# A change to a kernel

A Trainium2 kernel in raw Bass. Each change is traced through the code before it is run; then its result is given, and at the end why.

## The inputs

From the reference program:

~~~python
D_MODEL = 1024
BATCH = 1
SEQ = 512
DEPTH = 1
GRID_W = 64
CTX_LEN = 256
FNET_DIM = 512
FNET_GROUPS = 4
FNET_GROUP_DIM = FNET_DIM // FNET_GROUPS
HG_DIM = 512
HG_HEADS = 4
HG_HEAD_DIM = HG_DIM // HG_HEADS
HG_CHUNK = 16
D_FF = 2816
CONV_K = 3
N_MOD = 6
EPS = 1e-6
OFF_FNET = 0
OFF_Q = OFF_FNET + FNET_DIM
OFF_FF = OFF_Q + HG_DIM
OFF_FB = OFF_FF + HG_DIM
OFF_I = OFF_FB + HG_DIM
OFF_G = OFF_I + HG_DIM
OFF_GA = OFF_G + HG_DIM
OFF_GB = OFF_GA + D_MODEL
IN_DIM = OFF_GB + D_MODEL
DEPTH_2 = 2
N_MIXERS = 2
RET_HEADS = 4
RET_QK_DIM = D_MODEL // RET_HEADS
RET_V_DIM = 2 * D_MODEL // RET_HEADS
RET_CHUNK = 128
DECAY_EXP_FWD = 5.0
DECAY_EXP_BWD = 5.5
ROPE_BASE = 10000.0
CONV_WIDTH = 3
FFN_HIDDEN = -(-8 * D_MODEL // (3 * 256)) * 256
N_RET_LAYERS = (DEPTH_2 + N_MIXERS - 1) // N_MIXERS
N_CONV_LAYERS = DEPTH_2 // N_MIXERS
_drawn_inputs = setup_inputs
def setup_inputs(seed=0):
    out = dict(first_inputs(seed))
    for name, value in second_inputs(seed + 1).items():
        if name != "x":
            out[name + "_2"] = value
    return out
def setup_inputs(seed=0):
    import zlib
    import numpy as np
    out = dict(_drawn_inputs(seed))
    spreads = {}
    factors = {'ctx': 8.0,
     'c_ctx': 8.0,
     'hg_lb': 8.0,
     'hg_onorm_g': 4.394,
     'ffn_conv_b': 8.0,
     'norm_mix_2': 3.888,
     'norm_ffn_2': 6.544,
     'final_norm_2': 2.698}
    for name, (base, spread) in spreads.items():
        noise = np.random.default_rng([zlib.crc32(name.encode()), seed]).standard_normal(out[name].shape)
        drawn = base * np.exp(spread * noise) if base else spread * noise
        out[name] = jnp.asarray(drawn.astype(out[name].dtype))
    for name, factor in factors.items():
        out[name] = (out[name] * factor).astype(out[name].dtype)
    return out
~~~

## The kernel

This version passes the check below. Parts that the changes do not touch are left out, as marked.

~~~python
from contextlib import ExitStack
import numpy as np
import concourse.bass as bass
from concourse import mybir
F32 = mybir.dt.float32
F32R = mybir.dt.float32r
I32 = mybir.dt.int32
ALU = mybir.AluOpType
ACT = mybir.ActivationFunctionType
P = 128
D = 1024
KT = D // P
L, LC = 512, 256
# ... lines 14 to 17 left out
HT = FF // P
# ... lines 19 to 35 left out
B_DOWN = B_UP + 2 * HT
B_RET = B_DOWN + HT
B_SW0 = B_RET + 16 * HEADS
# ... lines 39 to 60 left out
MERGED = [("gate", 5, 0), ("gate", 5, 1), ("join", 0), ("gate", 6, 0), ("join", 1), ("gate", 6, 1), ("join", 2),
          ("gate", 7, 0), ("join", 3), ("gate", 7, 1), ("join", 4), ("join", 5), ("join", 6), ("join", 7)]
# ... lines 63 to 67 left out
def ends(lo, hi):
    return [m for m in range(18) if lo < KT * (m + 1) <= hi]
HALF = [slice(0, L // 2), slice(L // 2, L)]
class Block:
    def __init__(self, at, i=None, per=0):
        self.at, self.i, self.per = at, i, per
    def plus(self, n):
        return Block(self.at + n, self.i, self.per)
    def count(self, n=0):
        return self.at + n if self.i is None else self.i * self.per + (self.at + n)
    def loads(self):
        first = 16 * (self.at // RAW + 1)
        return first if self.i is None else self.i * (16 * self.per // RAW) + first
def program(nc, wstream, ada_kn, ada_nk, x_in, ctx1_in, ctx2_in, cols_in, crow_in, ident_in, masks_in,
            dft1_in, dft2_in, rope_in, dec_in, out):
    with ExitStack() as ctx:
# ... lines 84 to 92 left out
        def sb(name, shape, dt=F32, at=None):
            nbytes = 4 * int(np.prod(shape[1:]))
            return nc.alloc_sbuf_tensor_at(name, shape, dt, offset=region(nbytes) if at is None else at)
# ... lines 96 to 98 left out
        res = sb("res", [P, KT, L])
        KB = 1024
        r_hx = region(32 * KB)
        hx_hi = sb("hx_hi", [P, KT, L], F32R, r_hx)
        hx_lo = sb("hx_lo", [P, KT, L], F32R, r_hx + 16 * KB)
# ... lines 104 to 108 left out
        r_hc = region(16 * KB)
# ... lines 110 to 120 left out
        ada = sb("ada", [P, 128])
        ada_c = sb("ada_c", [P, 16])
        mod_a = sb("mod_a", [P, 2, KT])
# ... lines 124 to 127 left out
        hc_hi = sb("hc_hi", [P, KT, LC], F32R, r_hc)
        hc_lo = sb("hc_lo", [P, KT, LC], F32R, r_hc + 8 * KB)
        sq = [sb(f"sq{s}", [P, L], F32, r_scr + 2 * KB * s) for s in range(2)]
        std = sb("std", [P, L], F32, r_scr + 4 * KB)
        rstd = sb("rstd", [P, L], F32, r_scr + 6 * KB)
        tnorm = [sb(f"tnorm{s}", [P, L], F32, r_scr + (8 + 2 * s) * KB) for s in range(2)]
        c_sq, c_std, c_rstd = [], [], []
        for n, at in ((1, r_arena + 72 * KB), (2, r_hx + 16 * KB)):
# ... lines 136 to 143 stand in the diff
        ada_rows = sb("ada_rows", [2, 2 * D], F32, r_hc)
        ctx_t = sb("ctx_t", [P, KT, LC], F32, r_arena + 64 * KB)
        r_q, r_k, r_f, r_x, r_v = (r_arena + 16 * KB * n for n in range(5))
        hq = sb("hq", [P, LT, 2, HEADS, P], F32, r_q)
        hk = sb("hk", [P, LT, 2, HEADS, P], F32, r_k)
# ... lines 149 to 169 left out
        ut = sb("ut", [P, HEADS, L], F32, r_hc)
        gs = sb("gs", [P, HEADS, L], F32, r_hc + 8 * KB)
# ... lines 172 to 177 left out
        gate_at = [[r_f + 2 * KB, r_v + 8 * KB], [r_f + 6 * KB, r_v + 10 * KB], [r_f + 10 * KB, r_f + 14 * KB],
                   [r_v + 12 * KB, r_v + 14 * KB]] + [[r_hc + 4 * n * KB, r_hc + (4 * n + 2) * KB] for n in range(4)]
        gate = [[sb(f"gate{u}_{kind}", [P, L], F32, gate_at[u][kind]) for kind in range(2)] for u in range(KT)]
# ... lines 181 to 183 left out
        hid_hi = sb("hid_hi", [P, HT, L], F32R, r_hc)
        hid_lo = sb("hid_lo", [P, HT, L], F32R, r_hc + 44 * KB)
        sgate = [sb(f"sgate{s}", [P, L], F32, r_hc + (88 + 2 * s) * KB) for s in range(2)]
        hidden = [sb(f"hidden{s}", [P, L], F32, r_hc + (92 + 2 * s) * KB) for s in range(2)]
# ... lines 188 to 213 left out
        out_tok = sb("out_tok", [P, LT, D], F32, r_hx)
# ... lines 215 to 217 left out
        bank = [ctx.enter_context(nc.psum_tensor(f"bank{n}", [P, L], F32)) for n in range(8)]
        bx, by = bank[0:2], bank[2:4]
        bn = bank[5]
        bw = bank[6:8]
# ... lines 222 to 229 left out
        x_free, y_free = sem("x_free"), sem("y_free")
# ... lines 231 to 260 left out
        hid_l = sem("hid_l")
        ctx2_landed, rope_landed, dec_landed = sem("ctx2_landed"), sem("rope_landed"), sem("dec_landed")
# ... lines 263 to 278 left out
        class Norm:
            def __init__(self, sems, scratch, past=(), last=0):
                (self.sq_ready, self.summed, self.mm, self.root, self.rec, self.scaled, self.hi, self.lo) = sems
# ... lines 282 to 286 left out
        def norm_sems(name):
            return [sem(f"{name}_{n}") for n in ("sq", "summed", "mm", "root", "rec", "scaled", "hi", "lo")]
        shared = norm_sems("norm")
        last_halved = (0, 2, 1, 2, 1, 2, 0)
        n1x, n2, nmx, nffn0, nmix1, nffn1, nf2 = (
# ... lines 292 to 294 left out
        f_in, f_summed, f_mm, f_rooted, f_rec, f_done = (
            sem(f"norm_f_{n}") for n in ("sq", "summed", "mm", "root", "rec", "lo"))
        nf1 = Norm((f_in, f_summed, f_mm, f_rooted, f_rec, None, None, f_done), (f_sq, f_std, f_root, f_rstd))
        def split_hi(act, b):
            nb = b.plus(AHEAD)
            if nb.at >= N_BLOCKS:
                return
            act.wait_ge(raw_ready[nb.at % RAW], nb.loads())
            if nb.at >= RING:
                act.wait_ge(block_done, nb.count(1 - RING))
            nc.scalar.activation(w_hi[nb.at % RING][:], w_raw[nb.at % RAW][:], ACT.Copy).then_inc(hi_ready, 1)
        def split_lo(dve, b):
            nb = b.plus(AHEAD)
            if nb.at >= N_BLOCKS:
                return
            dve.wait_ge(hi_ready, nb.count(1))
            nc.vector.tensor_tensor(w_lo[nb.at % RING][:], w_raw[nb.at % RAW][:],
                                    w_hi[nb.at % RING][:].bitcast(F32), ALU.subtract).then_inc(lo_ready, 1)
# ... lines 313 to 352 left out
        def square(act, nm, j, src, n=L, scale=None):
            if j >= 3:
                act.wait_ge(nm.summed, nm.sums + j - 2)
            nc.scalar.activation((nm.std if j == 0 else nm.sq[j % 2])[:, :n], src[:, j, :], ACT.Square,
                                 scale=1.0 if scale is None else scale[:, j:j + 1]).then_inc(nm.sq_ready, 1)
        def add_square(dve, nm, j, n=L):
            if 1 <= j < KT - 1:
                dve.wait_ge(nm.sq_ready, nm.squares + j + 1)
                if j >= 2:
                    dve.wait_ge(nm.summed, nm.sums + j - 1)
                nc.vector.tensor_tensor(nm.std[:, :n], nm.std[:, :n], nm.sq[j % 2][:, :n], ALU.add)\
                    .then_inc(nm.summed, 1)
        def norm_pe(pe, nm, n, dst_bank):
            pe.wait_ge(nm.summed, nm.sums + KT - 2)
            nc.tensor.matmul(dst_bank[:, :n], ones[:], nm.std[:, :n], start=True, stop=False)
            pe.wait_ge(nm.sq_ready, nm.squares + KT)
            nc.tensor.matmul(dst_bank[:, :n], ones[:], nm.sq[(KT - 1) % 2][:, :n], start=False, stop=True)\
                .then_inc(nm.mm, 1)
        def half_sums_pe(pe, nm, h):
            cut = HALF[h]
            pe.wait_ge(nm.summed, nm.sums + KT - 2 + (h if nm.last == 2 else 0))
            nc.tensor.matmul(bn[:, cut], ones[:], nm.std[:, cut], start=True, stop=False)
            pe.wait_ge(nm.sq_ready, nm.squares + KT + nm.last * h)
            nc.tensor.matmul(bn[:, cut], ones[:], nm.sq[(KT - 1) % 2][:, cut], start=False, stop=True).then_inc(nm.mm, 1)
        def last_tiles_pe(pe, nm, tiles, both=0, sums_at=3):
            firsts = []
            def step(at, n, h):
                take, second, terms = tiles[at]
                b, t, hi, lo = terms[n]
# ... lines 382 to 387 left out
                return three((dst, second)[h][:, HALF[h]], [(wh, wl, hi[:, HALF[h]], lo[:, HALF[h]])],
# ... lines 389 to 407 left out
        def first_tiles_pe(pe, nm, jobs, beside=lambda k: None):
            def step(job, k, h):
                b, dst, ends = job
                wh, wl = wtile(b, k)
                ins = three(dst[:, HALF[h]], [(wh, wl, hx_hi[:, k, HALF[h]], hx_lo[:, k, HALF[h]])], k == 0, k == KT - 1)
                if ends and h == 1 and k == KT - 1:
                    ins.then_inc(block_done, 1)
            for b, _, _ in jobs[:2]:
                pe.wait_ge(lo_ready, b.count(1))
            for k in range(2):
                pe.wait_ge(nm.lo, nm.tiles + k + 1)
                for job in jobs[:2]:
                    step(job, k, 0)
            pe.wait_ge(lo_ready, jobs[2][0].count(1))
            for k in range(2):
                step(jobs[2], k, 0)
            for h in range(2):
                for k in range(2 if h == 0 else 0, KT):
# ... lines 426 to 434 stand in the diff
                                     scale=1.0 if scale is None else scale[:, j:j + 1]).then_inc(nm.sq_ready, 1)
            def root(h):
                act.wait_ge(nm.mm, nm.once + h + 1)
                nc.scalar.activation(nm.std[:, HALF[h]], bn[:, HALF[h]], ACT.Sqrt, scale=1.0 / D, bias=eps[:])\
                    .then_inc(nm.root, 1)
            def hi(j, h):
                act.wait_ge(nm.scaled, nm.tiles + KT * h + j + 1)
                nc.scalar.activation(hx_hi[:, j, HALF[h]], tnorm[j % 2][:, HALF[h]], ACT.Identity, bias=shift(j))\
# ... lines 443 to 472 stand in the diff
            return nc.vector.scalar_tensor_tensor(out=res[:, j, HALF[h]], in0=src[:, HALF[h]], scalar=gate,
                                                  in1=res[:, j, HALF[h]], op0=ALU.mult, op1=ALU.add)
        def half_square(dve, nm, h):
            dve.wait_ge(nm.sq_ready, nm.squares + KT - 1 + 2 * h)
# ... lines 477 to 488 stand in the diff
                nc.vector.reciprocal(nm.rstd[:, HALF[h]], nm.std[:, HALF[h]]).then_inc(nm.rec, 1)
                dve.wait_ge(nm.rec, nm.once + h + 1)
            def scaled(j, h):
                if j >= 2:
                    dve.wait_ge(nm.lo, nm.tiles + KT * h + j - 1)
                nc.vector.scalar_tensor_tensor(out=tnorm[j % 2][:, HALF[h]], in0=res[:, j, HALF[h]], scalar=gain(j),
                                               in1=nm.rstd[:, HALF[h]], op0=ALU.mult, op1=ALU.mult).then_inc(nm.scaled, 1)
            def lo(j, h):
                dve.wait_ge(nm.scaled, nm.tiles + KT * h + j + 1)
                dve.wait_ge(nm.hi, nm.tiles + KT * h + j + 1)
                nc.vector.scalar_tensor_tensor(out=hx_lo[:, j, HALF[h]], in0=tnorm[j % 2][:, HALF[h]], scalar=shift(j),
                                               in1=hx_hi[:, j, HALF[h]].bitcast(F32), op0=ALU.add, op1=ALU.subtract)\
                    .then_inc(nm.lo, 1)
            rec(0)
            scaled(0, 0)
            scaled(1, 0)
# ... lines 505 to 529 stand in the diff
                    lo(j - 1, 1)
            lo(KT - 1, 1)
            split_lo(dve, Block(first_block))
            dve.wait_ge(nm.lo, nm.tiles + 2 * KT)
        def norm_root(act, nm, n, src_bank, eps=eps_col):
            act.wait_ge(nm.mm, nm.once + 1)
            nc.scalar.activation(nm.rooted[:, :n], src_bank[:, :n], ACT.Sqrt, scale=1.0 / D,
                                 bias=eps[:]).then_inc(nm.root, 1)
        def norm_hi(act, nm, n, shift, dst, js=range(KT)):
            for j in js:
                act.wait_ge(nm.scaled, nm.tiles + j + 1)
                nc.scalar.activation(dst[:, j, :], tnorm[j % 2][:, :n], ACT.Identity, bias=shift(j)).then_inc(nm.hi, 1)
        def norm_rec(dve, nm, n=L):
            dve.wait_ge(nm.root, nm.once + 1)
            nc.vector.reciprocal(nm.rstd[:, :n], nm.rooted[:, :n]).then_inc(nm.rec, 1)
        def norm_lo(dve, nm, src, n, gain, shift, dst_hi, dst_lo, js=range(KT)):
            dve.wait_ge(nm.rec, nm.once + 1)
            def rest(j):
                dve.wait_ge(nm.scaled, nm.tiles + j + 1)
                dve.wait_ge(nm.hi, nm.tiles + j + 1)
                nc.vector.scalar_tensor_tensor(out=dst_lo[:, j, :], in0=tnorm[j % 2][:, :n], scalar=shift(j),
                                               in1=dst_hi[:, j, :].bitcast(F32), op0=ALU.add,
                                               op1=ALU.subtract).then_inc(nm.lo, 1)
            for j in js:
                if j >= 2:
                    dve.wait_ge(nm.lo, nm.tiles + j - 1)
                nc.vector.scalar_tensor_tensor(out=tnorm[j % 2][:, :n], in0=src[:, j, :], scalar=gain(j),
                                               in1=nm.rstd[:, :n], op0=ALU.mult, op1=ALU.mult).then_inc(nm.scaled, 1)
# ... lines 558 to 561 left out
        def rms_dve(dve, nm, gain):
            norm_rec(dve, nm)
            dve.wait_ge(nm.rec, nm.once + 1)
            for j in range(KT):
                nc.vector.scalar_tensor_tensor(out=res[:, j, :], in0=res[:, j, :], scalar=gain(j), in1=nm.rstd[:],
# ... lines 567 to 601 left out
        JX = {"gates": 0, "q": 8, "merge": 20, "up": 36, "ret": 80, "sw0": 80 + 10 * HEADS - 2}
# ... lines 603 to 605 left out
        JY = {"gates": 0, "merge": 8, "out": 24, "down": 32, "ret": 40,
              "sw0": 40 + 16 * HEADS}
# ... lines 608 to 628 left out
        def gate_block(i, n):
            b0, _, _, ob, _ = head_blocks(i)
            return Block(b0 + ob + (4 if i is None and n < 2 else 8) + n, i, 16)
        def value_block(i, n):
            b0, _, _, ob, _ = head_blocks(i)
# ... lines 634 to 636 left out
        def take_x(pe, job, i=None, per=0):
            if job >= 2:
                pe.wait_ge(x_free, before(job - 1, i, per))
            return bx[job % 2]
        def take_y(pe, job, i=None, per=0):
            if job >= 2:
                pe.wait_ge(y_free, before(job - 1, i, per))
            return by[job % 2]
# ... lines 645 to 649 left out
        def _(sp):
# ... lines 651 to 653 left out
            def x_load(n):
                tiles = slice(3 * n, min(3 * n + 3, KT))
                sp.dma_start(res[:, tiles, :], x_in[:, tiles, :]).then_inc(x_landed[n], 16)
# ... lines 657 to 692 left out
            for t, scaled, count in ((0, act_scaled, 1), (2, dve_scaled, 1), (1, act_scaled, 2), (3, dve_scaled, 2)):
                sp.wait_ge(scaled, count)
# ... lines 695 to 698 left out
        def hidden_down_pe(pe, first_block, job0, hid_ready, ready0, nm, beside, inside=none):
            for ct, tiles in down_jobs(first_block):
                if nm is not None and ct == KT - 1:
                    last_tiles_pe(pe, nm, [(lambda: take_y(pe, job0 + KT - 1), bw[1], [(b, t, hid_hi[:, k, :], hid_lo[:, k, :]) for b, t, k in tiles])],
                                  HT - 2 * KT)
                    continue
                dst = take_y(pe, job0 + ct)
# ... lines 706 to 716 left out
                if tiles[-1][1] != KT - 1:
                    ins.then_inc(down_done[first_block], 1)
                beside(ct)
        down_done = {B_DOWN: sem("down_done0"), B_SD0: sem("down_done1"), B_SD1: sem("down_done2")}
        def pair_pe(pe, nm, pair, ends=True, beside=none):
            for b, _ in pair:
                pe.wait_ge(lo_ready, b.count(1))
            for k in range(KT):
                beside(k)
# ... lines 726 to 733 left out
            for k in range(KT):
                wh, wl = wtile(b, k)
                ins = three(dst[:], [(wh, wl, hx_hi[:, k, :], hx_lo[:, k, :])], k == 0, k == KT - 1)
            ins.then_inc(block_done, 1)
        def swiglu_pe(pe, first_block, jx, jy, nm):
# ... lines 739 to 745 stand in the diff
                    for kind in range(2):
                        block_pe(pe, *job(i, u, kind))
        def square_pe(pe, first_block, jy, m_hi_, m_lo_, ready, nm):
            for j in range(KT - 2):
                b = Block(first_block + j)
                dst = take_y(pe, jy + j)
# ... lines 752 to 758 left out
            last_tiles_pe(pe, nm, [(lambda j=j: take_y(pe, jy + j), bw[j % 2], [(Block(first_block + j), k, m_hi_[:, k, :], m_lo_[:, k, :])
                                                                    for k in range(KT)]) for j in (KT - 2, KT - 1)])
        def values_pe(pe, b0, dsts, i=None, per=0):
            for n in range(4):
                b = Block(b0 + n, i, per)
# ... lines 764 to 774 left out
        ada_banks = [bw[0], bw[1], by[0], by[1]]
        third_gate = bw[0]
        six = [bx[0], bx[1], by[0], by[1], bw[0], bw[1]]
        @block.tensor
        def _(pe):
# ... lines 780 to 787 left out
            def ada0_turn(half):
                pe.wait_ge(ada0_rows, 2 * half + 2)
                for a in range(8):
                    ins = nc.tensor.transpose(bw[half][:, 2 * a:2 * a + 2], ada_rows[:, (8 * half + a) * P:(8 * half + a + 1) * P],
# ... lines 792 to 803 left out
            def gate_ctx(n, b):
                dc = take_y(pe, JY["gates"] + n)
# ... lines 806 to 829 left out
            pe.wait_ge(y_free, JY["merge"])
# ... lines 831 to 952 left out
            for g in range(HEADS):
                if g >= 2:
                    pe.wait_ge(ya_l, g - 1)
                for n, (t, cs, at, width) in enumerate(FOLDED):
                    ins = nc.tensor.matmul(bw[g % 2][:, at * P:(at + width) * P], pq[:, t, g, cs * P:(cs + 1) * P],
# ... lines 958 to 960 left out
            for n, (what, u, *kind) in enumerate(MERGED):
                b = Block(B_MERGE + n)
                if what == "gate":
                    block_pe(pe, b, take_x(pe, JX["merge"] + 2 * u + kind[0]))
# ... lines 965 to 968 left out
                for br, (yh, yl) in enumerate(((ya_hi, ya_lo), (yb_hi, yb_lo))):
                    dst = take_y(pe, JY["merge"] + 2 * u + br)
# ... lines 971 to 977 left out
            first_tiles_pe(pe, n2, [(*up_job(None, 0), True), (*up_job(None, 1), True), (Block(B_UP + 2), by[0], True)])
            block_pe(pe, Block(B_UP + 3), by[1])
# ... lines 980 to 982 left out
            def context_pe(job):
                if job == 5:
                    norm_pe(pe, nmc, LC, bank[4])
            hidden_down_pe(pe, B_DOWN, JY["down"], hid_l, 2, nmx, context_pe)
            def wo_pe(b0, jy, i, ready, nm=None):
                for n in range(4):
                    b = Block(b0 + n, i, 16)
                    pe.wait_ge(lo_ready, b.count(1))
                    if nm is not None and n == 3:
                        last_tiles_pe(pe, nm, [(lambda u=u: take_y(pe, jy + 6 + u), bw[u],
# ... lines 993 to 995 left out
                    for u in range(2):
                        dst = take_y(pe, jy + 2 * n + u, i, 16)
# ... lines 998 to 1003 left out
            def head_pe(i):
                b0, jx, jy, ob, oy = head_blocks(i)
                def context_keys(n):
                    b = Block(b0 + n, i, 16)
# ... lines 1008 to 1011 left out
                        wh, wl = wtile(b, k)
                        ins = three(dc[:, :LC], [(wh, wl, hc_hi[:, k, :], hc_lo[:, k, :])], k == 0, k == KT - 1)
                    ins.then_inc(block_done, 1)
                def context_sums(_):
# ... lines 1016 to 1022 stand in the diff
                    dst = take_y(pe, jy + n, i, 16) if n < 2 else bw[n - 2]
                    pe.wait_ge(lo_ready, b.count(1))
                    for k in range(KT):
                        wh, wl = wtile(b, k)
# ... lines 1027 to 1035 left out
                def gate_pe(n, dst, parts=(range(KT),), beside=none):
                    b = gate_block(i, n)
                    pe.wait_ge(lo_ready, b.count(1))
                    for part in parts:
# ... lines 1040 to 1044 left out
                        else:
                            beside(k)
# ... lines 1047 to 1051 left out
                if i is None:
                    pe.wait_ge(nf1.root, 1)
                    for n in range(2):
                        gate_pe(n, early_banks[n])
                else:
                    wo_pe(b0 + 4, jy + 2, i, lambda k: before(k, i, HEADS))
                pe.wait_ge(x_free, before(jx + 2, i, 10))
                if i is None:
                    pe.wait_ge(y_free, before(jy + oy + 2, i, 16))
# ... lines 1061 to 1064 left out
                else:
                    pe.wait_ge(y_free, before(jy + oy + 2, i, 16))
                pe.wait_ge(rot_l, per_head(i, 4, 4))
                for s, dst in enumerate(score_banks(i)):
                    if s in (2, 3):
                        pe.wait_ge(rv_l, per_head(i, KEYS, s - 1))
                    if s >= 4:
                        pe.wait_ge(y_free, before(jy + oy + s - 1, i, 16))
# ... lines 1073 to 1119 left out
            pe.wait_ge(nf2.summed, nf2.sums + KT - 2)
# ... lines 1121 to 1129 left out
        def swiglu_act(act, w, first_block, jx, jy, ada0_at):
            def two_tiles(i):
                for u in range(2):
# ... lines 1133 to 1143 left out
                    act.wait_ge(y_free, before(jy + u + 1, i, 2))
# ... lines 1145 to 1149 left out
        def square_act(act, first_block, job0, nm, beside=none):
            for j in range(KT - 1):
# ... lines 1152 to 1154 left out
                if j >= 1:
                    act.wait_ge(y_free, job0 + j)
                    square(act, nm, j - 1, res)
        def down_act(act, first_block, job0, norms, ada_of, beside, halved=True):
            ends = [tiles[-1][0].at - first_block for _, tiles in down_jobs(first_block)]
            for n in range(HT + 1):
# ... lines 1161 to 1163 left out
                for j in range(KT - 1 if halved else KT):
                    if ends[j] == n - 1:
                        act.wait_ge(y_free, job0 + j + 1)
# ... lines 1167 to 1175 left out
        def _(act):
# ... lines 1177 to 1212 left out
            for n in range(8):
# ... lines 1214 to 1222 left out
                nc.scalar.activation(sig[n % 2][:, L:], by[n % 2][:, :LC], ACT.Sigmoid).then_inc(y_free, 1)
# ... lines 1224 to 1226 left out
                act.wait_ge(y_free, JY["gates"] + n + 1)
# ... lines 1228 to 1249 left out
            for g in range(4):
                act.wait_ge(kc_turned, g + 1)
                nc.scalar.activation(kd_c[:, g // 2, 2 * (g % 2):2 * (g % 2) + 2, :, :].rearrange("p h t n -> p (h t n)"),
                                     bw[g % 2][:], ACT.Copy).then_inc(kd_ready, 1)
# ... lines 1254 to 1257 left out
            def dense_out(m):
# ... lines 1259 to 1264 left out
                else:
                    u, kind = divmod(m - 2 * HEADS, 2)
                    nc.scalar.activation(gate[u][kind][:], src[:], ACT.Sigmoid).then_inc(x_free, 1)
# ... lines 1268 to 1305 left out
            def readout(c):
# ... lines 1307 to 1311 left out
                nc.scalar.activation(sq[c % 2][:], bw[c % 2][:], ACT.Square).then_inc(osq_ready, 1)
            def channels(n):
                act.wait_ge(pq_mm, n + 1)
                nc.scalar.activation(pq[:, n // 2, 2 * (n % 2):2 * (n % 2) + 2, :].rearrange("p g n -> p (g n)"),
                                     by[n % 2][:], ACT.Copy).then_inc(pq_ready, 1)
# ... lines 1317 to 1333 left out
            split_hi(act, Block(B_FNET + 17))
# ... lines 1335 to 1344 left out
            for g in range(HEADS):
                act.wait_ge(ya_mm, g + 1)
                nc.scalar.activation(in_order(ya_hi, g), by_phase(bw[g % 2]), ACT.Copy).then_inc(ya_h, 1)
            for n, (what, u, *kind) in enumerate(MERGED):
                b = Block(B_MERGE + n)
                split_hi(act, b)
                ada_load(act, 17 + n)
                if what == "gate":
                    act.wait_ge(block_done, b.count(1))
                    nc.scalar.activation(gate[u][kind[0]][:], bx[kind[0]][:], ACT.Sigmoid).then_inc(x_free, 1)
# ... lines 1355 to 1359 left out
            transition_act(act, n2, JY["out"], lambda j: ada[:, 8 + j:9 + j], B_UP)
            act.wait_ge(n2.lo, n2.tiles + 2 * KT)
            def conv_in(i, s, at, banks=bx):
                for k in range(2):
                    b = Block(B_UP + 2 * (at + s) + k, i, 4)
                    if i is not None or s or k:
                        split_hi(act, b)
# ... lines 1367 to 1385 left out
            conv_in(0, 1, 0, by)
# ... lines 1387 to 1397 left out
            def context_act(job):
                if job == 0:
                    act.wait_ge(hid_l, 2 + HT)
                    act.dma_start(ctx2_t[:], ctx2_in).then_inc(ctx2_landed, 16)
                if job == 4:
# ... lines 1403 to 1409 stand in the diff
            down_act(act, B_DOWN, JY["down"], [(nmx, fcol), (nf1, None)], lambda n: ada_load(act, 33 + n) if n < 16 else None, context_act)
            transition_act(act, nmx, JY["down"], lambda j: ada[:, 32 + j:33 + j], B_RET, eps2_col, fcol, nf1)
            act.wait_ge(block_done, B_RET)
            act.dma_start(rope[:], rope_in).then_inc(rope_landed, 16)
            norm_hi(act, nmc, LC, lambda j: ada_c[:, j:j + 1], hc_hi)
            act.wait_ge(nmc.lo, nmc.tiles + KT)
            norm_root(act, nf1, L, bank[4])
            def head_act(i):
                b0, jx, jy, ob, oy = head_blocks(i)
# ... lines 1419 to 1421 left out
                else:
                    act.wait_ge(y_free, before(jy, i, 16))
# ... lines 1424 to 1429 left out
                for n in range(4):
                    b = Block(b0 + n, i, 16)
                    if n >= 1:
                        split_hi(act, b)
# ... lines 1434 to 1440 left out
                else:
                    for n in range(4):
                        split_hi(act, Block(b0 + 4 + n, i, 16))
# ... lines 1444 to 1458 left out
                if i is None:
                    for n in range(2):
                        split_hi(act, gate_block(i, n))
# ... lines 1462 to 1464 left out
                for n in range(4):
                    split_hi(act, value_block(i, n))
# ... lines 1467 to 1471 left out
                for first, n in enumerate(gates_between(i)):
                    split_hi(act, gate_block(i, n))
                    ada_load(act, at + 1, i, 8)
                    at += 1
                    if first == 0:
                        for s in range(KEYS):
                            act.wait_ge(y_free, before(jy + oy + 3 + s, i, 16))
# ... lines 1479 to 1487 left out
                if isinstance(i, int):
                    for n in range(1, 4):
                        split_hi(act, gate_block(i, n))
# ... lines 1491 to 1496 left out
                    split_hi(act, gate_block(i, 3).plus(1))
                    gated_hi(HEADS - 1)
                else:
                    split_hi(act, gate_block(i, 3).plus(1))
                    head_root()
                    for e in range(HEADS):
                        gated_hi(e)
            head_act(None)
# ... lines 1505 to 1516 stand in the diff
            down_act(act, B_SD0, JY["sd0"], [(nmix1, None)], lambda n: ada_load(act, 125 + n) if n < 3 else None, none)
            transition_act(act, nmix1, JY["sd0"], lambda j: ada[:, 80 + j:81 + j], B_CIN)
            act.wait_ge(block_done, B_CIN)
            for i in range(2):
                for u in range(4):
                    for kind in range(2):
                        b = Block(B_CIN + 3 * u + kind, i, 12)
                        if i or u or kind:
                            split_hi(act, b)
                        act.wait_ge(block_done, b.count(1))
                        nc.scalar.activation((cb if kind == 0 else cc)[u % 2][:], bx[kind][:], ACT.Copy)\
                            .then_inc(x_free, 1)
                    b = Block(B_CIN + 3 * u + 2, i, 12)
                    split_hi(act, b)
# ... lines 1531 to 1534 left out
            transition_act(act, nffn1, JY["cout"], lambda j: ada[:, 104 + j:105 + j], B_SW1)
# ... lines 1536 to 1538 left out
            def out_act(j):
# ... lines 1540 to 1543 left out
                nc.scalar.activation(gained[j % 2][:], res[:, j, :], ACT.Copy, scale=col("final2", j)).then_inc(gain_ready, 1)
                act.wait_ge(turned_out, j + 1)
                nc.scalar.activation(out_tok[:, :, j * P:(j + 1) * P], bw[j % 2][:].rearrange("p (t n) -> p t n", t=LT),
# ... lines 1547 to 1555 left out
        def swiglu_dve(dve, w, first_block, jy, ada_at):
            def two_tiles(i):
                for u in range(2):
                    b = Block(first_block + 2 * u, i, 4)
                    if u or not isinstance(i, int):
                        split_lo(dve, b)
                    if ada_at is not None:
                        ada_reduce(dve, ada_at + 2 * u, ROW_C2, i, 4)
                    split_lo(dve, b.plus(1))
# ... lines 1565 to 1567 left out
                    dve.wait_ge(x_free, before((JX["sw0"] if w == 0 else JX["sw1"]) + u + 1, i, 2))
                    nc.vector.tensor_tensor(sw[u][:], sw[u][:], by[(jy + u) % 2][:], ALU.mult).then_inc(y_free, 1)
                    dve.wait_ge(y_free, before(jy + u + 1, i, 2))
# ... lines 1571 to 1578 left out
        def down_dve(dve, first_block, job0, gate, norms, ada_of, beside=none):
            jobs = list(down_jobs(first_block))
            inside = 0
            halved = norms[0] is not nf2
            for n in range(HT):
                if n < HT - 1 or not halved:
                    split_lo(dve, Block(first_block + n))
                ada_of(n)
                for ct, tiles in jobs:
                    if tiles[-1][0].at == first_block + n:
# ... lines 1589 to 1593 left out
                        if tiles[-1][1] == KT - 1:
                            dve.wait_ge(block_done, first_block + n + 1)
                        else:
                            inside += 1
                            dve.wait_ge(down_done[first_block], inside)
                        nc.vector.scalar_tensor_tensor(out=res[:, ct, :], in0=by[(job0 + ct) % 2][:], scalar=gate(ct),
                                                       in1=res[:, ct, :], op0=ALU.mult, op1=ALU.add)\
                            .then_inc(y_free, 1)
# ... lines 1602 to 1604 left out
        def square_dve(dve, first_block, job0, gate, nm, beside=none):
            for j in range(KT - 2):
                split_lo(dve, Block(first_block + j))
                beside(j)
                dve.wait_ge(block_done, first_block + j + 1)
                nc.vector.scalar_tensor_tensor(out=res[:, j, :], in0=by[(job0 + j) % 2][:], scalar=gate(j),
                                               in1=res[:, j, :], op0=ALU.mult, op1=ALU.add).then_inc(y_free, 1)
# ... lines 1612 to 1621 left out
        def _(dve):
# ... lines 1623 to 1742 left out
            for n, (c, d) in enumerate(UPDATES):
# ... lines 1744 to 1755 left out
                for h in range(HEADS):
                    ins = nc.vector.scalar_tensor_tensor(out=new[:, h, :], in0=old[:, h, :],
                                                         scalar=ttot[:, c, HEADS * (1 - d) + h:HEADS * (1 - d) + h + 1],
                                                         in1=by[n % 2][:, h * P:(h + 1) * P], op0=ALU.mult, op1=ALU.add)
                ins.then_inc(upd_done, 1)
            for m in ends(BEHIND_UPDATES - 2 * each, BEHIND_UPDATES):
                split_lo(dve, Block(B_FNET + m + 1))
            dve.wait_ge(o_mm, LT)
            for c in range(LT):
                if c == 2:
                    split_lo(dve, Block(B_FNET + 17))
# ... lines 1767 to 1780 left out
            for g in range(HEADS):
                dve.wait_ge(ya_h, g + 1)
                nc.vector.tensor_tensor(in_order(ya_lo, g), by_phase(bw[g % 2]), in_order(ya_hi, g).bitcast(F32),
                                        ALU.subtract).then_inc(ya_l, 1)
            for n, (what, u, *kind) in enumerate(MERGED):
                b = Block(B_MERGE + n)
                split_lo(dve, b)
                ada_reduce(dve, 16 + n, ROW_C)
                if what == "gate":
# ... lines 1790 to 1792 left out
                for kind in range(2):
                    nc.vector.tensor_tensor(gate[u][kind][:], gate[u][kind][:], by[kind][:], ALU.mult).then_inc(y_free, 1)
                dve.wait_ge(y_free, JY["merge"] + 2 * u + 2)
                nc.vector.tensor_tensor(mt[u % 2][:], gate[u][0][:], gate[u][1][:], ALU.add).then_inc(m_f, 1)
# ... lines 1797 to 1801 left out
            def modulation(at, gain_at, count, v=0, src=None):
                s = ada if src is None else src
                nc.vector.scalar_tensor_tensor(out=mod_a[:, v, :], in0=s[:, at:at + 8], scalar=1.0,
# ... lines 1805 to 1808 left out
            square_dve(dve, B_OUT, JY["out"], lambda j: ada[:, j:j + 1], n2,
                       lambda j: ada_reduce(dve, 30 + j, ROW_C) if j < 2 else None)
            dve.wait_ge(ada_cols, 32)
            transition_dve(dve, n2, lambda j: dve.wait_ge(block_done, B_OUT + j + 1),
                           lambda j: ada[:, 0 + j:1 + j], lambda j: mod_a[:, 0, j:j + 1],
                           lambda j: ada[:, 8 + j:9 + j], B_UP)
# ... lines 1815 to 1823 left out
                        nc.vector.scalar_tensor_tensor(
                            out=grid, in0=zpad[s][k][:, t // 3:t // 3 + ROWS, t % 3:t % 3 + GRID],
                            scalar=cols[:, bass.ds(cw, 1)], in1=grid, op0=ALU.mult, op1=ALU.add).then_inc(tap_done, 1)
            dve.wait_ge(lo_ready, B_DOWN + AHEAD)
            def context_dve(job):
# ... lines 1829 to 1835 stand in the diff
                    nc.vector.tensor_tensor(mod_a[:, 0, :], mod_a[:, 0, :], col("final1", 0, KT), ALU.mult)\
                        .then_inc(mod_ready, 1)
                    modulation(8, COLS["mix"], 6, 1, ada_c)
            down_dve(dve, B_DOWN, JY["down"], lambda j: ada[:, 24 + j:25 + j], (nmx, nf1),
                     lambda n: ada_reduce(dve, 32 + n, ROW_C2, row_c=ROW_CTX2) if n < 16 else None, context_dve)
            transition_dve(dve, nmx, lambda j: dve.wait_ge(block_done, B_DOWN + HT), lambda j: ada[:, 24 + j:25 + j],
                           lambda j: mod_a[:, 0, j:j + 1], lambda j: ada[:, 32 + j:33 + j], B_RET,
                           lambda j: dve.wait_ge(nf1.mm, 1) if j == 6 else None)
            norm_lo(dve, nmc, ctx2_t, LC, lambda j: mod_a[:, 1, j:j + 1], lambda j: ada_c[:, j:j + 1], hc_hi, hc_lo)
            dve.wait_ge(rope_landed, 16)
            dve.wait_ge(nmc.lo, nmc.tiles + KT)
# ... lines 1847 to 1859 stand in the diff
                            dve.wait_ge(wo_half, before(4 * head0 + n + 1, i, 4))
                        else:
                            dve.wait_ge(block_done, b.count(1))
# ... lines 1863 to 1871 stand in the diff
                b0, jx, jy, ob, oy = head_blocks(i)
                a0 = 48 if i is None else 56
                def rotated_lo(n):
                    dve.wait_ge(rot_h, per_head(i, 4, n + 1))
                    hi, lo = (t[:, n % 2, :L] for t in ((rq_hi, rq_lo) if n < 2 else (rk_hi, rk_lo)))
                    nc.vector.tensor_tensor(lo, rot[n % 2][:], hi.bitcast(F32), ALU.subtract).then_inc(rot_l, 1)
                def rotate(n):
                    src, ht = (by if n < 2 else bw)[n % 2][:].rearrange("p (r c) -> p r c", r=ROWS), n % 2
# ... lines 1880 to 1890 left out
                    ins.then_inc(y_free if n < 2 else rot_p, 1)
                    if n < 2:
                        dve.wait_ge(y_free, before(jy + n + 1, i, 16))
# ... lines 1894 to 1898 left out
                for n in range(4):
                    b = Block(b0 + n, i, 16)
                    if n >= 1:
                        split_lo(dve, b)
# ... lines 1903 to 1913 left out
                else:
                    dve.wait_ge(ada_cols, 56)
                    dve.wait_ge(nf1.lo, KT)
# ... lines 1917 to 1921 left out
                    wo_dve(b0 + 4, jy + 2, i, 0, beside=keys)
                plan, o_at = gate_plan(i)
                at = a0
                if i is None:
                    for n in range(2):
                        split_lo(dve, gate_block(i, n))
                        ada_reduce(dve, at, ROW_C2, i, 8)
                        at += 1
                for n in range(4):
                    split_lo(dve, value_block(i, n))
# ... lines 1932 to 1942 left out
                between = gates_between(i)
                for s in range(KEYS):
# ... lines 1945 to 1950 left out
                    nc.vector.tensor_tensor(rt[s % 2][:], score_banks(i)[s][:], dec[:, w:w + L], ALU.mult).then_inc(y_free, 1)
                    if s >= 1:
                        dve.wait_ge(y_free, before(jy + oy + 2 + s, i, 16))
                        scores_lo(s - 1)
                dve.wait_ge(y_free, before(jy + oy + 2 + KEYS, i, 16))
# ... lines 1956 to 1968 left out
                last = isinstance(i, int)
# ... lines 1970 to 2013 left out
            transition_dve(dve, nffn0, lambda j: dve.wait_ge(*((wo_half, 4 * HEADS) if j == KT - 2 else (block_done, B_SW0))),
                           lambda j: ada[:, 48 + j:49 + j], lambda j: mod_a[:, 0, j:j + 1],
                           lambda j: ada[:, 56 + j:57 + j], B_SW0)
            dve.wait_ge(nffn0.lo, nffn0.tiles + 2 * KT)
# ... lines 2018 to 2022 left out
            transition_dve(dve, nmix1, lambda j: dve.wait_ge(block_done, B_SD0 + HT),
# ... lines 2024 to 2029 left out
            for i in range(2):
                for u in range(4):
# ... lines 2032 to 2037 left out
                    nc.vector.tensor_tensor(cpad[s][:, 1:L + 1], cc[s][:], by[u % 2][:], ALU.mult).then_inc(y_free, 1)
                    dve.wait_ge(y_free, before(JY["cin"] + u + 1, i, 4))
# ... lines 2040 to 2059 left out
            transition_dve(dve, nffn1, lambda j: dve.wait_ge(block_done, B_COUT + j + 1),
# ... lines 2061 to 2065 left out
            dve.wait_ge(y_free, JY["sd1"] + 8)
# ... lines 2067 to 2081 left out
        def _(pool):
# ... lines 2083 to 2085 left out
            for j in range(1, KT - 1):
                pool.wait_ge(n1c.sq_ready, j + 1)
                if j >= 2:
                    pool.wait_ge(n1c.summed, j - 1)
                nc.gpsimd.tensor_tensor(n1c.std[:, :LC], n1c.std[:, :LC], n1c.sq[j % 2][:, :LC], ALU.add)\
                    .then_inc(n1c.summed, 1)
# ... lines 2092 to 2107 left out
            def hidden_lo(i, s, at):
                pool.wait_ge(hid_f, before(at + s + 1, i, 2))
                pool.wait_ge(hid_h, before(at + s + 1, i, 2))
                hi, lo = (h[:, at + s, :] if i is None else
                          h[:, bass.ds(i * 2 + (at + s), 1), :].rearrange("p o n -> p (o n)")
                          for h in (hid_hi, hid_lo))
                nc.gpsimd.tensor_tensor(lo, hidden[s][:], hi.bitcast(F32), ALU.subtract).then_inc(hid_l, 1)
# ... lines 2115 to 2126 left out
def stream_blocks(inputs):
# ... lines 2128 to 2150 left out
    for h in range(HEADS):
        parts += [tiles(ret[:, h * 256:(h + 1) * 256]), tiles(ret[:, D + h * 256:D + (h + 1) * 256])]
        parts += outs[h - 1:h]
        gate = tiles(ret[:, 4 * D + h * L:4 * D + (h + 1) * L])
# ... lines 2155 to 2234 left out
~~~

## The check

Each version is built for the chip and then run in the instruction-level simulator with its race detector on. The run must end, and the outputs must be finite and agree with the reference within bounds. A version can fail by a data race, a semaphore race, a deadlock, NaN or inf, wrong values, a read of memory that it has not written, or a refusal by the build. The simulator fills memory that was never written with NaN and refuses most reads of bytes that still belong to an earlier tile. The race detector takes semaphore waits and drains, with what follows from them, as order. Queue order serves between TensorE's matmuls and transposes, except in the row-tile case below; on another engine it does not order a compute instruction's write after an earlier compute instruction's read, whatever the distance. It also counts as data races, when nothing orders them, two engines on one PSUM bank and 32-partition quadrant, reads included; two matmuls from different row tiles of one tiling mode into one bank and quadrant; and two Pool instructions in which different Q7 cores both read or both write the same 16 partitions, the cores being counted from each operand's start partition. A wait on an engine's compute instruction covers its earlier compute instructions. Most reads of SBUF or PSUM bytes last written under another tensor's name are refused, padding included.

## Change 1, to the kernel above

~~~diff
--- before.py
+++ after.py
@@ -136,8 +136,8 @@
             c_sq.append([sb(f"c{n}_sq{s}", [P, LC], F32, at + KB * s) for s in range(2)])
             c_std.append(sb(f"c{n}_std", [P, LC], F32, at + 2 * KB))
             c_rstd.append(sb(f"c{n}_rstd", [P, LC], F32, at + 3 * KB if n == 1 else r_crow + 4 * KB))
-        f_sq = [sb(f"f_sq{s}", [P, L], F32, r_hx + (28 + 2 * s) * KB) for s in range(2)]
-        f_std = sb("f_std", [P, L], F32, r_hx + 26 * KB)
+        f_sq = [sb(f"f_sq{s}", [P, L], F32, r_hx + (26 + 4 * s) * KB) for s in range(2)]
+        f_std = sb("f_std", [P, L], F32, r_hx + 28 * KB)
         f_root = sb("f_root", [P, L], F32, r_arena + 76 * KB)
         f_rstd = sb("f_rstd", [P, L], F32, r_arena + 78 * KB)
         ada_w0 = sb("ada_w0", [P, 2, KT, 2, L], F32, r_arena)
@@ -426,9 +426,10 @@
                     pe.wait_ge(nm.lo, nm.tiles + KT * h + k + 1)
                     for job in jobs:
                         step(job, k, h)
+                    if h == 0 and k == 2:
+                        beside(k)
                     if h == 0 and k == 3:
                         half_sums_pe(pe, nm, 1)
-                        beside(k)
         def transition_act(act, nm, job, shift, first_block, eps=eps_col, scale=None, extra=None):
             def last_square(j, h):
                 nc.scalar.activation(nm.sq[j % 2][:, HALF[h]], res[:, j, HALF[h]], ACT.Square,
@@ -443,30 +444,23 @@
                     .then_inc(nm.hi, 1)
             last = range(KT - nm.last, KT)
             nc.scalar.activation(table_col[:], eps_col[:], ACT.Sqrt)
-            act.wait_ge(nm.summed, nm.sums + KT - 3)
             for n, j in enumerate(last):
+                act.wait_ge(nm.summed, nm.sums + j - 2)
                 act.wait_ge(half_added, nm.halved + n + 1)
                 last_square(j, 0)
             root(0)
-            if nm is not nffn0:
-                split_hi(act, Block(first_block - 1))
-            hi(0, 0)
-            hi(1, 0)
-            if nm.last == 2:
-                act.wait_ge(y_free, job + KT - 1)
-                last_square(KT - 2, 1)
-            hi(2, 0)
-            hi(3, 0)
-            act.wait_ge(y_free, job + KT)
-            last_square(KT - 1, 1)
+            split_hi(act, Block(first_block - 1))
+            for j in range(4):
+                hi(j, 0)
+            for j in last:
+                act.wait_ge(y_free, job + j + 1)
+                last_square(j, 1)
             if extra is not None:
                 square(act, extra, KT - 1, res)
-            hi(4, 0)
-            hi(5, 0)
+            for j in range(4, KT):
+                hi(j, 0)
             root(1)
             split_hi(act, Block(first_block))
-            hi(6, 0)
-            hi(7, 0)
             for j in range(KT):
                 hi(j, 1)
         def half_update(dve, j, h, src, gate):
@@ -477,12 +471,13 @@
             dve.wait_ge(nm.summed, nm.sums + KT - 3 + h)
             nc.vector.tensor_tensor(nm.std[:, HALF[h]], nm.std[:, HALF[h]], nm.sq[0][:, HALF[h]], ALU.add)\
                 .then_inc(nm.summed, 1)
-        def last_half_dve(dve, nm, gate):
+        def last_half_dve(dve, nm, gate, between=lambda j: None):
             for n, j in enumerate(range(KT - nm.last, KT)):
                 dve.wait_ge(half_done, nm.halved + n + 1)
                 half_update(dve, j, 0, by[j % 2], gate(j)).then_inc(half_added, 1)
-                if j == KT - 2:
-                    half_square(dve, nm, 0)
+                between(j)
+            if nm.last == 2:
+                half_square(dve, nm, 0)
         def transition_dve(dve, nm, done, gate, gain, shift, first_block, late=lambda j: None):
             def rec(h):
                 dve.wait_ge(nm.root, nm.once + h + 1)
@@ -505,25 +500,22 @@
             lo(0, 0)
             scaled(2, 0)
             lo(1, 0)
-            if nm is not nffn0:
-                split_lo(dve, Block(first_block - 1))
-            if nm.last == 2:
-                done(KT - 2)
-                half_update(dve, KT - 2, 1, bw[0], gate(KT - 2)).then_inc(y_free, 1)
+            split_lo(dve, Block(first_block - 1))
+            lo(2, 0)
             scaled(3, 0)
-            done(KT - 1)
-            half_update(dve, KT - 1, 1, bw[1], gate(KT - 1)).then_inc(y_free, 1)
+            for j in range(KT - nm.last, KT):
+                done(j)
+                half_update(dve, j, 1, bw[j % 2], gate(j)).then_inc(y_free, 1)
+            lo(3, 0)
+            scaled(4, 0)
             if nm.last == 2:
                 half_square(dve, nm, 1)
-            lo(2, 0)
-            for j in range(4, 7):
-                scaled(j, 0)
+            for j in range(4, KT):
                 late(j)
-                lo(j - 1, 0)
+                lo(j, 0)
+                if j < KT - 1:
+                    scaled(j + 1, 0)
             rec(1)
-            scaled(7, 0)
-            lo(6, 0)
-            lo(7, 0)
             for j in range(KT):
                 scaled(j, 1)
                 if j >= 1:
@@ -739,7 +731,8 @@
             def job(i, u, kind):
                 return (Block(first_block + 2 * u + kind, i, 4),
                         (take_x if kind == 0 else take_y)(pe, (jx if kind == 0 else jy) + u, i, 2))
-            first_tiles_pe(pe, nm, [(*job(None, u, kind), True) for u, kind in ((0, 0), (0, 1), (1, 0))])
+            first_tiles_pe(pe, nm, [(*job(None, 0, 0), True), (Block(first_block + 1), by[jy % 2], True),
+                                    (*job(None, 1, 0), True)])
             block_pe(pe, *job(None, 1, 1))
             with pe.Fori(0, HT // 2 - 1) as i:
                 for u in (2, 3):
@@ -1016,7 +1009,7 @@
                     pe.wait_ge(nmc.root, nmc.once + 1)
                     norm_pe(pe, nf1, L, bank[4])
                 if i is None:
-                    jobs = [(Block(b0 + n), take_y(pe, jy + n) if n < 2 else bw[0], n < 2) for n in range(3)]
+                    jobs = [(Block(b0 + n), by[(jy + n) % 2] if n < 2 else bw[0], n < 2) for n in range(3)]
                     first_tiles_pe(pe, nmx, jobs, context_sums)
                 for n in range(3 if i is None else 0, 4):
                     b = Block(b0 + n, i, 16)
@@ -1403,7 +1396,7 @@
                     act.wait_ge(ctx2_landed, 16)
                     for j in range(KT):
                         square(act, nmc, j, ctx2_t, LC)
-                if job == 6:
+                if job == 5:
                     norm_root(act, nmc, LC, bank[4])
             act.wait_ge(fcol_ready, 2)
             act.wait_ge(block_done, B_DOWN)
@@ -1505,12 +1498,11 @@
             with act.Fori(0, LAST) as i:
                 head_act(i)
             head_act(LAST)
-            for n in range(4):
-                if n >= 1:
-                    split_hi(act, Block(B_SW0 - 4 + n))
-                    for j in (2 * n - 2, 2 * n - 1):
-                        act.wait_ge(y_free, JY["sw0"] - 8 + j + 1)
-                        square(act, nffn0, j, res)
+            for j in range(6):
+                act.wait_ge(y_free, JY["sw0"] - 8 + j + 1)
+                square(act, nffn0, j, res)
+                if j in (0, 2):
+                    split_hi(act, Block(B_SW0 - 4 + j // 2 + 1))
             transition_act(act, nffn0, JY["sw0"] - 8, lambda j: ada[:, 56 + j:57 + j], B_SW0)
             act.wait_ge(nffn0.lo, nffn0.tiles + 2 * KT)
             swiglu_act(act, 0, B_SW0, JX["sw0"], JY["sw0"], 80)
@@ -1829,7 +1821,7 @@
                 if job == 4:
                     for j in range(KT):
                         add_square(dve, nmc, j, LC)
-                if job == 6:
+                if job == 5:
                     norm_rec(dve, nmc, LC)
                     dve.wait_ge(ada_cols, 48)
                     modulation(40, COLS["mix"], 4)
@@ -1847,13 +1839,12 @@
             def wo_dve(b0, jy, i, head0, split_from=0, nm=None, beside=none):
                 for n in range(4):
                     b = Block(b0 + n, i, 16)
+                    if nm is not None and n == 3:
+                        last_half_dve(dve, nm, lambda j: ada[:, 48 + j:49 + j],
+                                      lambda j: add_square(dve, nm, 5) if j == KT - 2 else None)
+                        return
                     if n >= split_from:
                         split_lo(dve, b)
-                    if nm is not None and n == 3:
-                        for j in (4, 5):
-                            add_square(dve, nm, j)
-                        last_half_dve(dve, nm, lambda j: ada[:, 48 + j:49 + j])
-                        return
                     for u in range(2):
                         j = 2 * n + u
                         if u == 0:
@@ -1863,9 +1854,8 @@
                         nc.vector.scalar_tensor_tensor(out=res[:, j, :], in0=by[u][:], scalar=ada[:, 48 + j:49 + j],
                                                        in1=res[:, j, :], op0=ALU.mult, op1=ALU.add)\
                             .then_inc(y_free, 1)
-                        if nm is not None and u == 1:
-                            add_square(dve, nm, j - 3)
-                            add_square(dve, nm, j - 2)
+                        if nm is not None:
+                            add_square(dve, nm, j - 1)
                     beside(n)
                 dve.wait_ge(y_free, before(jy + 8, i, 16))
             def head_dve(i):
~~~

### Trace

1. Hunks, in order.
- f_sq/f_std: f_sq0 at r_hx+26 KB, f_std at 28, f_sq1 at 30 (were 28, 26, 30).
- first_tiles_pe: `beside(k)` at k==2, ahead of half_sums_pe.
- transition_act: summed waits per tile; block first_block-1 split there for every norm; second-half squares after hi(3,0); root(1) after hi(7,0).
- last_half_dve: `between` hook; half_square(0) after both updates.
- transition_dve: new order of lo, scaled, half updates; late(j) before lo(j,0).
- swiglu_pe and head_pe(None): y banks indexed directly, without take_y's y_free wait.
- context_act and context_dve: nmc root and reciprocal at job 5.
- wo tail: ACT and DVE squares, sums and splits reordered for nffn0.

2. Scratch over hx_lo. Tile j of hx_lo is r_hx+16+2j KB, so f_sq0 lies on tile 5, f_std on 6, f_sq1 on 7. Can lo(5,0) overwrite a live f_sq0, now that late(6) comes after it? The last reader of f_sq0 is add_square(6) of nf1 on DVE. It must be inside down_dve: PE needs `nm.summed >= KT-2` for nf1 and the transition adds nothing to nf1. lo(5,0) waits `nm.scaled, nm.tiles + 6`, a later DVE instruction, which covers the earlier read. f_std and f_sq1 are read by PE's norm_pe(nf1); lo(6,0) and lo(7,0) follow late(6), which waits nf1.mm >= 1. Closed. The union 26..32 KB is unchanged, as is ACT's `block_done, B_DOWN` wait before the squares.

3. PE beside at k==2. norm_pe(nf1) waits nf1.sq_ready 8, from `square(act, extra, KT - 1, res)`. ACT gets there after hi(0..3,0) and y_free job+8. DVE gives scaled(3), then done(7), then the update with y_free. done(7) is block_done B_DOWN+HT, finished by PE before first_tiles_pe. Nothing there needs PE's k=3. DVE waits nf1.mm only before lo(6,0). bank[4] was read by ACT's nmc root, and PE waits nmc.root. No cycle.

4. ACT first-half squares. For last=2, j=6 waits sums+4 and overwrites sq[0], last read by the fourth sum (tile 4); j=7 waits sums+5 and overwrites sq[1], read by the fifth sum (tile 5). For last=1, j=7 waits 5. Each matches.

5. half_square(0) now follows update 7. Could half_done 2 need it? half_sums_pe(0) itself waits sq_ready squares+8, which needs last_square(7,0), which needs half_added 2 and hence half_done 2. So PE must already have signalled both before the sums in the passing order. half_square(0) waits sq_ready 7 and summed 5; PE then sees 6. Closed.

6. transition, last=2, joint order. DVE: rec0, s0, s1, lo0, s2, lo1, split_lo, lo2, s3, updates 6 and 7, lo3, s4, half_square(1), lo4, s5, lo5, s6, lo6, s7, lo7, rec1. ACT: root0, split_hi, hi0..3, squares (6,1), (7,1), hi4..7, root1, split_hi, hi(.,1). half_square(1) needs sq_ready 9, given after hi3 and y_free job+7: available. lo4 needs hi4, which needs s4: available. PE k=3 needs lo 4, then summed 7 and sq_ready 10: available; this gives mm for root1. rec1 needs root1, which needs hi7 and therefore s7: issued before rec1. No cycle. tnorm: s(j) waits lo(j-2), which waited hi(j-2), so both readers are covered. s(0,1) writes the other half.

7. Do hi(2), hi(3) and lo(2), now before the second-half updates, overwrite an input of PE's last tiles? The addresses of m_hi and the convolution output are in left-out lines. Their producers (merge gates, head gates, convolution input blocks) still use hx while tiles are filled, in loops, so they cannot share it; hid_hi/lo start at r_hc. ctx2 scratch takes 16..19 KB, tiles 0 and 1, not tile 2. No printed line gives an overlap.

8. Direct y banks. JY["sw0"] = 40+16*4 = 104, so by[0]; nffn0's tile 6 is job 102, by[0]. Can PE overwrite it before DVE has read it? PE's first step waits `nm.lo, nm.tiles + 1`, from lo(0,0), issued by DVE after last_half_dve. A wait on an engine's compute instruction covers its earlier compute instructions, so both half-0 reads of by[0], by[1] are done. Second halves lie in bw. In head None, by[0] and by[1] have the same cover, including tile 6 read whole in down_dve; bw[0] is unused by nmx with last=1. Increments by consumers come after all of nm.lo, hence after the old y_free increments; no new mixed increment. The later take_y(jy+1) still waits y_free jy.

9. PSUM conflict while DVE reads bw[1] in update (7,1)? PE by then writes by, bx, bn, bank[4] or bw[0]. The Trainium skill's page "PSUM — Partial Sum Buffer" makes collisions a matter of bank and quadrant; these banks differ. bw[1] is reused only at n=3 after first_tiles_pe has waited for all lo.

10. nmc at job 5. PE's norm_pe is issued after job 5 and needs nmc sums from context 4. Job 5 ends with tile 132, in block 16; DVE has then run ada_reduce for n up to 15, columns 47, so `ada_cols, 48` can be met. ACT reaches it at n=17: split_hi(B_DOWN+17) needs the `raw_ready` load and PE progress, and DVE has already posted y_free for job 5. The old job 6 had the same lag of one block. ACT's square(5) needs three sums. The nearby down_act and down_dve lines are left out, but the dependency shift gives no cycle.

11. wo tail. ACT: square 0, split -3, square 1, square 2, split -2, squares 3, 4, 5. DVE adds tile j-1 at tile j: calls -1 and 0 do nothing, tile 1 at j=2, tile 4 at j=5, tile 5 in `between`. j=2: add 1 needs sq_ready 2, given. j=3: add 2 needs square 2, whose y_free came earlier. DVE split_lo(-2) needs split_hi(-2) after square 2: given. j=4: add 3 needs square 3, which waits summed 1. j=5: add 4 needs square 4, which waits summed 2. Then square 5 waits summed 3 and add 5 waits sq_ready 6. Five sums in total, as half_square needs.

12. Splits. ACT: -3, -2, then -1 in the transition. DVE: n=1, n=2, returning before n=3's split, then -1 in the transition. Each once, in the same order. Is block B_SW0+2 ready in time? n2 already places this split there, and its third job waits after two tiles, so AHEAD is at least 3; blocks B_SW0 and +1 come from splits -3 and -2. PE's wait for the third comes after lo 2, and DVE's split_lo waits only on ACT's split after root(0). Closed.

13. Weighing. No fault follows. The riskiest new access is lo(5,0) over f_sq0 ahead of the nf1.mm wait, closed by `dve.wait_ge(nm.scaled, nm.tiles + KT * h + j + 1)`; next is the unguarded by[] write, closed by `pe.wait_ge(nm.lo, nm.tiles + k + 1)`. What remains is in the left-out parts of down_act, down_dve and last_tiles_pe. The forecast is a pass.

Verdict before the run: it passes the check (chance of passing: 85 in 100).

### Result

The version passed the check.

## Why change 1 passed

A near version failed with a data race:

~~~text
RaceCondition: Single-core race (core 0)
WRITE(ctx2_t_197) without proper synchronization with prior op WRITE(f_std_101) which is Activation instruction #523, but this WRITE is only synchronized with Activation instructions through #518. The current op is SDMA packets on HWDGE queue of Activation (qActDynamicHW) engines 0,1,2,3,4,5,6,7,8,9,10,11,12,13,14,15 (#38 on engine 0).
Prior Instruction I-9639 : ACT Activation out=[dt.float32@f_std_101_set:[[512, 128], [1, 512]]] in=[dt.float32@res_59_set:[[4096, 128], [1, 512]], 0, 1, 0] func=ActivationFunctionType.Square  update:S[norm_f_sq]++1
[cut]
~~~

From that version to this one (the hunks that bear on the fault; one other is left out):

~~~diff
--- before.py
+++ after.py
@@ -137,6 +137,6 @@
             c_std.append(sb(f"c{n}_std", [P, LC], F32, at + 2 * KB))
             c_rstd.append(sb(f"c{n}_rstd", [P, LC], F32, at + 3 * KB if n == 1 else r_crow + 4 * KB))
-        f_sq = [sb(f"f_sq{s}", [P, L], F32, r_hc + (90 + 2 * s) * KB) for s in range(2)]
-        f_std = sb("f_std", [P, L], F32, r_hc + 88 * KB)
+        f_sq = [sb(f"f_sq{s}", [P, L], F32, r_hx + (26 + 4 * s) * KB) for s in range(2)]
+        f_std = sb("f_std", [P, L], F32, r_hx + 28 * KB)
         f_root = sb("f_root", [P, L], F32, r_arena + 76 * KB)
         f_rstd = sb("f_rstd", [P, L], F32, r_arena + 78 * KB)
@@ -478,5 +479,5 @@
             if nm.last == 2:
                 half_square(dve, nm, 0)
-        def transition_dve(dve, nm, done, gate, gain, shift, first_block):
+        def transition_dve(dve, nm, done, gate, gain, shift, first_block, late=lambda j: None):
             def rec(h):
                 dve.wait_ge(nm.root, nm.once + h + 1)
@@ -511,4 +512,5 @@
                 half_square(dve, nm, 1)
             for j in range(4, KT):
+                late(j)
                 lo(j, 0)
                 if j < KT - 1:
@@ -1830,5 +1832,6 @@
                      lambda n: ada_reduce(dve, 32 + n, ROW_C2, row_c=ROW_CTX2) if n < 16 else None, context_dve)
             transition_dve(dve, nmx, lambda j: dve.wait_ge(block_done, B_DOWN + HT), lambda j: ada[:, 24 + j:25 + j],
-                           lambda j: mod_a[:, 0, j:j + 1], lambda j: ada[:, 32 + j:33 + j], B_RET)
+                           lambda j: mod_a[:, 0, j:j + 1], lambda j: ada[:, 32 + j:33 + j], B_RET,
+                           lambda j: dve.wait_ge(nf1.mm, 1) if j == 6 else None)
             norm_lo(dve, nmc, ctx2_t, LC, lambda j: mod_a[:, 1, j:j + 1], lambda j: ada_c[:, j:j + 1], hc_hi, hc_lo)
             dve.wait_ge(rope_landed, 16)
~~~

The delicate place is the scratch of `nf1`, which lies in `hx_lo`. At `r_hx + 26`, 28 and 30 KB, `f_sq[0]`, `f_std` and `f_sq[1]` occupy tiles 5, 6 and 7. PE reads `f_std` and `f_sq[1]` in `norm_pe(pe, nf1, L, bank[4])`. DVE overwrites them in `lo(6, 0)` and `lo(7, 0)`, both issued after `late(6)`, which waits `nf1.mm`. Tile 5 is overwritten before that wait, but it now holds `f_sq[0]`. Its last reader is the DVE sum of tile 6, an earlier instruction that the `nm.scaled` wait in `lo(5, 0)` covers. Before the change `late(6)` stood ahead of `lo(5, 0)`, so `f_std` could lie in tile 5. The swap of addresses matches the later wait.

The near version put the three buffers at `r_hc + 88` to 94 KB and had no `late`. Its message names a DMA write of `ctx2_t` over `f_std`, last written by ACT's Square #523, with order established only through #518. `ctx2_t`'s address is not printed, so the overlap comes from the message. Its rule: issuing the DMA from ACT does not order it after that Square; a wait or an explicit drain must. The addresses under `r_hx` avoid the pair, and `late` then guards the reuse they bring.

The trace in hindsight. The forecast was right. Step 2 decided it, by placing each scratch buffer on its `hx_lo` tile and setting `lo(5,0)` apart from `late(6)`. It never tested `ctx2_t` against `f_std`, the pair in the near run; only its remark that the 26 to 32 KB union is unchanged bears on that. Steps 2, 7, 10 and 12 rest partly on left-out lines: the nf1 sums in `down_dve`, the addresses of `m_hi` and the convolution output, the down-projection loops, and `AHEAD`. The pass settles those doubts for the simulator. Nothing was run on a chip.

To carry over. When a wait that guards reused scratch moves past one tile's overwrite, recheck which buffer lies under each tile and who reads it last. When scratch moves to another region, also check it against DMA destinations there, since issue from the same engine is not a wait.
